# A change to a kernel

A Trainium2 kernel in raw Bass. Each change is traced through the code before it is run; then its result is given, and at the end why.

## The inputs

From the reference program:

~~~python
D_MODEL = 1024
BATCH = 1
SEQ = 256
DEPTH = 2
DEC_BATCH = 1
DEC_SEQ = 256
PAST_LEN = 128
GLA_HEADS = 4
GLA_DK = 64
GLA_DV = 128
GLA_KW = GLA_HEADS * GLA_DK
GLA_WIDTH = GLA_HEADS * GLA_DV
GLA_GATE_RANK = 16
GLA_GATE_TEMP = 16.0
GLA_CHUNK = 64
HY_WIDTH = D_MODEL - GLA_WIDTH
HY_ORDER = 2
HY_DIRS = 2
HY_SHORT = 3
HY_BANDS = 8
HY_EMB = 1 + 2 * HY_BANDS
HY_FFN = 64
HY_N_FILT = HY_ORDER * HY_DIRS * HY_WIDTH
HY_FAST_DECAY = 0.3
HY_SLOW_DECAY = 1.5
HY_DECAY_TARGET = 1e-2
D_FF = -(-8 * D_MODEL // (3 * 256)) * 256
NORM_EPS = 1e-6
IN_SIZES = (GLA_KW, GLA_KW, GLA_WIDTH, GLA_WIDTH, 2 * GLA_GATE_RANK, (HY_ORDER + 1) * HY_WIDTH)
IN_WIDTH = sum(IN_SIZES)
kernel_name = "hybrid_gla_hyena_encoder"
_drawn_inputs = setup_inputs
def setup_inputs(seed: int = 0) -> dict:
    key = jax.random.key(seed)
    keys = jax.random.split(key, 26)
    def nrm(i, shape, scale):
        return scale * jax.random.normal(keys[i], shape, jnp.float32)
    L = DEPTH
    return {
        'x_prompt': nrm(0, (BATCH, SEQ, D_MODEL), 1.0),
        'x_sample': nrm(1, (DEC_BATCH, DEC_SEQ, D_MODEL), 1.0),
        'norm_mix': 1.0 + nrm(2, (L, D_MODEL), 0.02),
        'w_in': nrm(3, (L, D_MODEL, IN_WIDTH), D_MODEL ** -0.5),
        'gla_wg_f': nrm(4, (L, GLA_GATE_RANK, GLA_KW), GLA_GATE_RANK ** -0.5),
        'gla_bg_f': nrm(5, (L, GLA_KW), 0.1),
        'gla_wg_b': nrm(6, (L, GLA_GATE_RANK, GLA_KW), GLA_GATE_RANK ** -0.5),
        'gla_bg_b': nrm(7, (L, GLA_KW), 0.1),
        'gla_norm': 1.0 + nrm(8, (L, GLA_DV), 0.02),
        'hy_conv_w': nrm(9, (L, HY_SHORT, (HY_ORDER + 1) * HY_WIDTH), 0.5),
        'hy_conv_b': nrm(10, (L, (HY_ORDER + 1) * HY_WIDTH), 0.02),
        'hy_w1': nrm(11, (L, HY_EMB, HY_FFN), HY_EMB ** -0.5),
        'hy_b1': nrm(12, (L, HY_FFN), 0.1),
        'hy_freq1': 1.0 + nrm(13, (L, HY_FFN), 0.02),
        'hy_w2': nrm(14, (L, HY_FFN, HY_FFN), HY_FFN ** -0.5),
        'hy_b2': nrm(15, (L, HY_FFN), 0.1),
        'hy_freq2': 1.0 + nrm(16, (L, HY_FFN), 0.02),
        'hy_w3': nrm(17, (L, HY_FFN, HY_N_FILT), 0.01),
        'hy_skip': nrm(18, (L, HY_ORDER, HY_WIDTH), 0.1),
        'hy_norm': 1.0 + nrm(19, (L, HY_WIDTH), 0.02),
        'w_out': nrm(20, (L, D_MODEL, D_MODEL), D_MODEL ** -0.5),
        'norm_ffn': 1.0 + nrm(21, (L, D_MODEL), 0.02),
        'w_gate': nrm(22, (L, D_MODEL, D_FF), D_MODEL ** -0.5),
        'w_up': nrm(23, (L, D_MODEL, D_FF), D_MODEL ** -0.5),
        'w_down': nrm(24, (L, D_FF, D_MODEL), D_FF ** -0.5),
        'norm_final': 1.0 + nrm(25, (D_MODEL,), 0.02),
    }
def setup_inputs(seed=0):
    import zlib
    import numpy as np
    out = dict(_drawn_inputs(seed))
    spreads = {}
    factors = {'gla_bg_f': 3.488,
     'gla_bg_b': 3.5,
     'gla_norm': 5.228,
     'hy_freq1': 3.156,
     'hy_freq2': 2.682,
     'hy_norm': 2.991,
     'norm_ffn': 2.913,
     'norm_final': 2.812}
    for name, (base, spread) in spreads.items():
        noise = np.random.default_rng([zlib.crc32(name.encode()), seed]).standard_normal(out[name].shape)
        drawn = base * np.exp(spread * noise) if base else spread * noise
        out[name] = jnp.asarray(drawn.astype(out[name].dtype))
    for name, factor in factors.items():
        out[name] = (out[name] * factor).astype(out[name].dtype)
    return out
~~~

## The kernel

This version passes the check below. Parts that the changes do not touch are left out, as marked.

~~~python
import math
from contextlib import ExitStack
import numpy as np
import concourse.bass as bass
from concourse import mybir
F32 = mybir.dt.float32
F32R = mybir.dt.float32r
U8 = mybir.dt.uint8
ALU = mybir.AluOpType
ACT = mybir.ActivationFunctionType
P = 128
D_MODEL, SEQ, NSEQ, DEPTH = 1024, 256, 2, 2
TOK = SEQ * NSEQ
HEADS, DK, DV, RANK, TEMP = 4, 64, 128, 16, 16.0
HY, ORDERS = 512, 2
EMB, FFN_HY = 17, 64
# ... lines 17 to 21 left out
TT = TOK // P
# ... lines 23 to 38 left out
START_BANKS = ((0, 1), (2, 3), (6, 7), (4, 5))
FREE_BANKS = (0, 1, 6, 7)
# ... lines 41 to 50 stand in the diff
B_AT = {(13, 0): 0, (14, 1): 1, (17, 1): 2, (18, 0): 3, (20, 0): 4, (20, 1): 5, (22, 1): 6, (23, 0): 7}
W3_AT = {(5, 0): (0, 0), (5, 1): (0, 1), (7, 1): (1, 0), (8, 0): (1, 1)}
# ... lines 53 to 72 left out
K_DFT = K_FEAT + SEQ
K_INV = K_DFT + 4 * 2 * P
K_WIN = K_INV + 4 * SEQ
# ... lines 76 to 84 left out
PLACE = {g: i for i, g in enumerate(RINGED)}
class Signal:
    def __init__(self, sem, per_layer):
        self.sem, self.per_layer = sem, per_layer
    def at(self, L, n):
        return L * self.per_layer + n
class Steps:
    def __init__(self, sem):
        self.sem, self.n = sem, 0
    def next(self):
        self.n += 1
        return self.n
def build(nc, x_d, units_d, par_d, cst_d, mask_d, gain_d, y_d):
    with ExitStack() as ctx:
        base = (nc.sbuf_base + 63) // 64 * 64
        place = [base]
        def sb(name, cols, dt=F32, at=None):
            size = cols * (1 if dt == U8 else 4)
            off = at
            if at is None:
                off = place[0]
                place[0] += (size + 31) // 32 * 32
            return nc.alloc_sbuf_tensor_at(name, [P, cols], dt, offset=off)
        def sem(name):
            return ctx.enter_context(nc.semaphore(name))
        x = sb("x", TT * D_MODEL)[:, :].rearrange("p (t d) -> p t d", t=TT)
        h_hi = sb("h_hi", KT * TOK, F32R)[:, :].rearrange("p (k t) -> p k t", k=KT)
        h_lo = sb("h_lo", KT * TOK, F32R)[:, :].rearrange("p (k t) -> p k t", k=KT)
        w_raw = sb("w_raw", RAW * 1024)[:, :].rearrange("p (r c) -> p r c", r=RAW)
# ... lines 114 to 120 stand in the diff
        gain_at = place[0]
        gain = sb("gain", D_MODEL)
# ... lines 123 to 125 left out
        oss = sb("oss", HEADS * TT)
        u_tok = sb("u_tok", 2 * HY, at=xs_at)[:, :].rearrange("p (t c) -> p t c", t=2)
        prod = sb("prod", 2 * HY, at=xs_at + 8 * HY)[:, :].rearrange("p (r c) -> p r c", r=2)
        sq = sb("sq", 2 * D_MODEL, at=xs_at)[:, :].rearrange("p (s c t) -> p s c t", s=NSEQ, c=CT)
        sg = sb("sg", 2 * TOK, at=xs_at)[:, :].rearrange("p (r t) -> p r t", r=2)
        hid = sb("hid", 2 * TOK, at=xs_at + 8 * TOK)[:, :].rearrange("p (r t) -> p r t", r=2)
        mix = place[0]
        g12 = sb("g12", 2 * HEADS * TOK)
        g1 = g12[:, 0:HEADS * TOK].rearrange("p (h t) -> p h t", h=HEADS)
        g2 = g12[:, HEADS * TOK:2 * HEADS * TOK].rearrange("p (h t) -> p h t", h=HEADS)
        w_aside = sb("w_aside", 4 * 1024, F32R, at=mix)[:, :].rearrange("p (r v c) -> p r v c", r=2, v=2)
        cum_at = place[0]
        cum = sb("cum", HEADS * TOK)[:, :].rearrange("p (h t) -> p h t", h=HEADS)
        bt = sb("bt", HEADS * TOK)[:, :].rearrange("p (h t) -> p h t", h=HEADS)
# ... lines 140 to 146 stand in the diff
        kf = sb("kf", ORDERS * COMPS * HY)[:, :].rearrange("p (o f c) -> p o f c", o=ORDERS, f=COMPS)
        u_at = place[0]
        u = sb("u", 12 * TOK)[:, :].rearrange("p (c t) -> p c t", c=12)
# ... lines 150 to 152 left out
        hid_hi = sb("hid_hi", FT * TOK, F32R, at=mix)[:, :].rearrange("p (f t) -> p f t", f=FT)
        hid_lo = sb("hid_lo", FT * TOK, F32R, at=mix + 4 * FT * TOK)[:, :].rearrange("p (f t) -> p f t", f=FT)
        net_at = u_at + 8 * 4 * TOK
        assert mix + 8 * FT * TOK <= net_at
        ab = [t.rearrange("p (t k) c -> p t k c", t=2) for t in (spec, u[:, 8:12])]
        arg = sb("arg", SEQ, at=net_at)
        turn = sb("turn", SEQ, at=net_at + 4 * SEQ)
        hid1 = sb("hid1", SEQ, at=net_at + 8 * SEQ)
        hid_a = sb("hid_a", SEQ, at=gain_at)
        hid_b = sb("hid_b", SEQ, at=gain_at + 4 * SEQ)
        glr_t = sb("glr_t", TOK, at=ring_at + 16 * TOK)
        zlog = u[:, 0:HEADS]
        zneg = v_tok.rearrange("p h t c -> p h (t c)")
        silu_r = kf[:, 0]
        rstd = kf[:, 1, 0]
        mg_hi = sb("mg_hi", HEADS * TOK, F32R, at=cum_at)[:, :].rearrange("p (k t) -> p k t", k=HEADS)
        mg_lo = sb("mg_lo", HEADS * TOK, F32R, at=cum_at + 4 * HEADS * TOK)[:, :].rearrange("p (k t) -> p k t", k=HEADS)
# ... lines 170 to 176 stand in the diff
        feat = cst[0:EMB, K_FEAT:K_FEAT + SEQ]
        skip_sel = cst[:, K_ID + SKIP_ROW:K_ID + SKIP_ROW + P]
# ... lines 179 to 181 left out
        ps = ctx.enter_context(nc.psum_tensor("ps", [P, 8, TOK], F32))
# ... lines 183 to 211 left out
        hy_rms = Signal(sem("s_hy_rms"), 1)
        osq = Signal(sem("s_osq"), 4)
# ... lines 214 to 219 stand in the diff
        ahi = Signal(sem("s_ahi"), 8)
        alo = Signal(sem("s_alo"), 8)
# ... lines 222 to 233 left out
        zmin = Signal(sem("s_zmin"), 4)
# ... lines 235 to 242 left out
        xld = Signal(sem("s_xld"), 32)
        pair = Signal(sem("s_pair"), 16)
        cross = Signal(sem("s_cross"), 4)
        big = Signal(sem("s_big"), 4)
        put = Signal(sem("s_put"), 40)
# ... lines 248 to 250 left out
        op_ = Signal(sem("s_op"), 4)
        oc = Signal(sem("s_oc"), 4)
# ... lines 253 to 262 left out
        hlo = Signal(sem("s_hlo"), FT)
        dve = Steps(sem("s_dve"))
# ... lines 265 to 275 stand in the diff
            return t.rearrange("p (n e s) -> p n e s", e=2, s=s)
        def half(n):
            return slice(HALF * n, HALF * n + HALF)
        def tok(tt):
            return slice(P * tt, P * tt + P)
        block = ctx.enter_context(nc.Block())
        @block.sync
        def _(sp):
# ... lines 284 to 292 left out
            for L in range(DEPTH):
                for n in range(UNITS):
# ... lines 295 to 297 left out
                    if L == 0 and n == 1:
                        sp.dma_start(mask_f, mask_d).then_inc(s_mask, 16)
# ... lines 300 to 317 left out
        def _(act):
            def hi_unit(g):
# ... lines 320 to 327 left out
                else:
                    act.wait_ge(pair.sem, pair.at(g // UNITS, 16))
                nc.scalar.activation(w_tile(g, 0), w_raw[:, g % RAW], ACT.Copy).then_inc(s_hi, 1)
# ... lines 331 to 340 left out
            def x_root(b, tt):
                act.wait_ge(xpre.sem, xpre.at(b, tt + 1))
                act.wait_ge(xsq.sem, xsq.at(b, 2 * tt + 2))
                nc.scalar.activation(rs[:, tt:tt + 1], ss[:, 2 * tt + 1:2 * tt + 2], ACT.Sqrt,
                                     bias=rs[:, TT + tt:TT + tt + 1], scale=1.0 / D_MODEL).then_inc(xrt.sem, 1)
            def x_round(b, tt):
                for n in range(2):
                    act.wait_ge(xt.sem, xt.at(b, 2 * tt + n + 1))
                    nc.scalar.activation(h_hi[:, 4 * n:4 * n + 4, tok(tt)],
                                         ps[:, norm_banks(b)[tt][n], :].rearrange("p (k t) -> p k t", k=4),
                                         ACT.Copy).then_inc(xhi.sem, 1)
# ... lines 352 to 372 left out
            def round_tile(L, n):
                act.wait_ge(normed.sem, normed.at(L, n + 1))
                dst, src = (mg_hi[:, n], silu_r[:, n]) if n < HEADS else (mh_hi[:, n - HEADS], u[:, 8 + n - HEADS])
                nc.scalar.activation(dst, src, ACT.Copy).then_inc(ahi.sem, 1)
            def sine_of(L, n, dst, rows):
                act.wait_ge(turned.sem, turned.at(L, n + 1))
                nc.scalar.activation(dst[0:rows, :], arg[0:rows, :], ACT.Sin).then_inc(sine.sem, 1)
# ... lines 380 to 384 left out
            def gate_logs(L):
# ... lines 386 to 389 left out
                for h in range(HEADS):
                    act.wait_ge(zabs.sem, zabs.at(L, h + 1))
                    a = acs.next()
                    nc.scalar.activation(zlog[:, h], zlog[:, h], ACT.Exp, scale=-1.0).then_inc(acs.sem, 1)
                for h in range(HEADS):
                    act.wait_ge(acs.sem, a - (HEADS - 1 - h))
                    nc.scalar.activation(zlog[:, h], zlog[:, h], ACT.Ln, bias=1.0).then_inc(zln.sem, 1)
            def shift_sums(L, h):
                act.wait_ge(scan.sem, scan.at(L, h + 1))
                b, c = (t[:, h].rearrange("p (s t) -> p s t", s=NSEQ) for t in (bt, cum))
                nc.scalar.activation(b[0:DK], c[0:DK], ACT.Copy)
                nc.scalar.activation(b[DK:P, :, 1:SEQ], c[DK:P, :, 0:SEQ - 1], ACT.Copy).then_inc(btd.sem, 1)
            def evacuate(L, t):
# ... lines 403 to 407 left out
                if kind == "glr":
                    nc.scalar.activation(glr_t[:, :], b, ACT.Copy).then_inc(glrt.sem, 1)
                elif kind == "v":
                    nc.scalar.activation(u[:, 8 + i], b, ACT.Copy).then_inc(evac.sem, 1)
# ... lines 412 to 415 left out
                else:
                    c = BRANCH[kind] + i
                    if kind == "hv":
                        act.wait_ge(scan.sem, scan.at(L, HEADS))
                    if kind == "x2":
# ... lines 421 to 458 stand in the diff
                act.wait_ge(vtp.sem, vtp.at(L, h + 1))
                if h == 0:
                    act.wait_ge(scan.sem, scan.at(L, HEADS))
                nc.scalar.activation(v_tok[:, h].rearrange("p t c -> p (t c)"), ps[:, 6 + h % 2, :],
# ... lines 463 to 471 stand in the diff
                    nc.scalar.activation(u_tok[:, t], ps[:, 6 + t, :], ACT.Copy).then_inc(utc.sem, 1)
            def hyena_square(L, s):
# ... lines 474 to 479 left out
                nc.scalar.activation(sq[:, s], u[:, 8:12, SEQ * s:SEQ * s + SEQ], ACT.Square).then_inc(sqd.sem, 1)
            norm(0, 0)
            for L in range(DEPTH):
# ... lines 483 to 490 stand in the diff
                        v_copy(L, V_AT[slot - 1, 1])
                    if (slot - 1, 1) in T_AT:
                        turn_copy(L, T_AT[slot - 1, 1])
                    for h in range(HEADS):
                        if slot == 4 * h + 5:
                            cross_level(L, h)
                        if slot == 4 * h + 6:
                            big_levels(L, h)
                        if slot == 4 * h + 9:
                            o_copy(L, h)
                    if slot == 21:
# ... lines 502 to 507 stand in the diff
                        round_tile(L, 0)
# ... lines 509 to 544 left out
                for f in range(FT):
# ... lines 546 to 553 left out
                    nc.scalar.activation(hid_hi[:, f], hid[:, f % 2], ACT.Copy).then_inc(hhi.sem, 1)
# ... lines 555 to 569 left out
        def _(pool):
# ... lines 571 to 583 left out
            def exponents(L, slot):
                hp = step_at(slot - 3)
# ... lines 586 to 590 left out
                for l in STEPS[p]:
                    s, n = LEVELS[l], lvl(h, l)
                    if n >= FACT:
                        old_h, old_l = divmod(n - FACT, len(LEVELS))
                        pool.wait_ge(pair.sem, pair.at(L, 4 * old_h + STEP_OF[old_l] + 1))
# ... lines 596 to 639 left out
        def _(v):
# ... lines 641 to 646 left out
            def x_mean(b, tt):
                v.wait_ge(xsq.sem, xsq.at(b, 2 * tt + 1))
                nc.vector.tensor_scalar(rs[:, TT + tt:TT + tt + 1], ss[:, 2 * tt:2 * tt + 1], 1.0 / D_MODEL, EPS,
                                        ALU.mult, ALU.add).then_inc(xpre.sem, 1)
# ... lines 651 to 662 left out
            def x_diagonal(b, tt):
                v.wait_ge(xrt.sem, xrt.at(b, tt + 1))
                a = dve.next()
                nc.vector.reciprocal(rs[:, tt:tt + 1], rs[:, tt:tt + 1]).then_inc(dve.sem, 1)
                v.wait_ge(dve.sem, a)
                nc.vector.tensor_scalar(diag[:, tt % 2], ident, rs[:, tt:tt + 1], None, ALU.mult).then_inc(xdg.sem, 1)
            def x_scale(b, tt):
                v.wait_ge(xrt.sem, xrt.at(b, tt + 1))
                a = dve.next()
                nc.vector.reciprocal(rs[:, tt:tt + 1], rs[:, tt:tt + 1]).then_inc(dve.sem, 1)
# ... lines 673 to 675 left out
                for n in range(2):
                    nc.vector.scalar_tensor_tensor(out=x[:, tt, half(n)], in0=x[:, tt, half(n)],
                                                   scalar=rs[:, tt:tt + 1], in1=gain[:, half(n)], op0=ALU.mult,
                                                   op1=ALU.mult).then_inc(xsd.sem, 1)
# ... lines 680 to 707 left out
            def reduce_turn(L, n, rows, bank, b, f):
# ... lines 709 to 714 left out
                nc.vector.tensor_scalar(t, ps[0:rows, bank, 0:SEQ], par[0:rows, b:b + 1], par[0:rows, f:f + 1],
                                        ALU.add, ALU.mult).then_inc(dve.sem, 1)
# ... lines 717 to 719 left out
                nc.vector.tensor_scalar(k, t, 1.0 / (2 * math.pi), magic, ALU.mult, ALU.add).then_inc(dve.sem, 1)
# ... lines 721 to 738 left out
            def window(L, o, t):
                for k in range(2):
                    n = 2 * t + k
                    v.wait_ge(abp.sem, abp.at(L, 4 * o + n + 1))
                    nc.vector.tensor_tensor(ab[o][:, t, k], ps[:, w3_bank(L, n), :], win[:, t], ALU.mult)\
                        .then_inc(abw.sem, 1)
            def gate_parts(L):
                for h in range(HEADS):
                    v.wait_ge(zabs.sem, zabs.at(L, h + 1))
                    nc.vector.tensor_scalar(zneg[:, h], ps[:, 2 + h, :], par[:, C_BG + h:C_BG + h + 1], 0.0,
                                            ALU.add, ALU.min).then_inc(zmin.sem, 1)
                nc.vector.memset(bt.rearrange("p h (s t) -> p (h s) t", s=NSEQ)[DK:P, :, 0:1], 0.0)
            def evacuate(L, t):
# ... lines 752 to 754 left out
                scale, fwd, bwd = (DK ** -0.5, g2, g1) if kind == "q" else (1.0, g1, g2)
                for n in range(2):
                    h = 2 * i + n
                    rows = slice(DK * n, DK * n + DK)
                    nc.vector.tensor_scalar(fwd[0:DK, h], b[rows], scale, None, ALU.mult)
                    last = nc.vector.tensor_scalar(bwd[DK:P, h], b[rows], scale, None, ALU.mult)
                last.then_inc(qk.sem, 1)
            def gate_sums(L, h):
                v.wait_ge(zln.sem, zln.at(L, h + 1))
                v.wait_ge(zmin.sem, zmin.at(L, h + 1))
                for s in range(NSEQ):
                    cols = slice(SEQ * s, SEQ * s + SEQ)
                    last = nc.vector.tensor_tensor_scan(cum[:, h, cols], zneg[:, h, cols], zlog[:, h, cols],
                                                        0.0, ALU.add, ALU.subtract)
                last.then_inc(scan.sem, 1)
            def scaled(L, slot):
                hp = step_at(slot - 4)
                if not hp:
                    return
                h, p = hp
                if p == 0:
                    v.wait_ge(qk.sem, qk.at(L, 3 + h // 2))
# ... lines 777 to 802 stand in the diff
                kind, i = KINDS[t]
                if kind not in BRANCH:
                    return
                c = BRANCH[kind] + i
                b = ps[:, t % 2, :].rearrange("p (s t) -> p s t", s=NSEQ)
                v.wait_ge(mid.sem, mid.at(L, CONVS[t]))
                a = dve.next()
                nc.vector.scalar_tensor_tensor(out=u_seq[:, c, :, 1:SEQ], in0=b[:, :, 0:SEQ - 1],
                                               scalar=par[:, C_CW + c:C_CW + c + 1], in1=u_seq[:, c, :, 1:SEQ],
                                               op0=ALU.mult, op1=ALU.add).then_inc(dve.sem, 1)
                v.wait_ge(dve.sem, a)
                nc.vector.scalar_tensor_tensor(out=u_seq[:, c, :, 0:SEQ - 1], in0=b[:, :, 1:SEQ],
                                               scalar=par[:, C_CW + 24 + c:C_CW + 25 + c],
                                               in1=u_seq[:, c, :, 0:SEQ - 1],
                                               op0=ALU.mult, op1=ALU.add).then_inc(conv.sem, 1)
            def products(L, n):
# ... lines 819 to 824 left out
                nc.vector.tensor_tensor(spec[:, 2 * d], ur, kr, ALU.mult)
                nc.vector.tensor_tensor(prod[:, 0], ui, ki, ALU.mult)
                nc.vector.tensor_tensor(prod[:, 1], ur, ki, ALU.mult)
                nc.vector.tensor_tensor(spec[:, 2 * d + 1], ui, kr, ALU.mult).then_inc(prd.sem, 1)
            def gating(L, n):
# ... lines 830 to 832 left out
                z = u[:, 4 * (o + 1) + 2 * b:4 * (o + 1) + 2 * b + 2, SEQ * s:SEQ * s + SEQ]
                nc.vector.tensor_tensor(z, ps[:, 6 + b, :].rearrange("p (c t) -> p c t", c=2), z, ALU.mult)\
# ... lines 835 to 841 stand in the diff
                v.wait_ge(evac.sem, evac.at(L, EVACS[U_OUT - HEADS + h]))
                nc.vector.scalar_tensor_tensor(out=silu_r[:, h], in0=ps[:, 2 + h, :], scalar=par[:, C_GN:C_GN + 1],
                                               in1=silu_r[:, h], op0=ALU.mult, op1=ALU.mult).then_inc(normed.sem, 1)
            norm(0)
            v.wait_ge(s_mask, 16)
            nc.vector.tensor_copy(mask.rearrange("p l d c -> p (l d c)"), mask_f).then_inc(s_pre0, 1)
            v.wait_ge(s_pre0, 1)
            v.wait_ge(s_par, 16)
            for L in range(DEPTH):
                for slot in range(U_OUT):
# ... lines 852 to 858 left out
                        products(L, D_AT[slot - 1, 1])
                    if slot:
# ... lines 861 to 868 stand in the diff
                        gate_sums(L, 0)
                    if KINDS[slot][0] in ("q", "k"):
# ... lines 871 to 882 left out
                    if slot == 21:
                        v.wait_ge(osum.sem, osum.at(L, HEADS))
                        nc.vector.tensor_scalar(oss[:, :], oss[:, :], 1.0 / DV, EPS, ALU.mult, ALU.add)\
# ... lines 886 to 899 stand in the diff
                        o_gate(L, 2)
                    if (slot, 0) in D_AT:
# ... lines 902 to 906 left out
                nc.vector.tensor_scalar(rstd, ps[:, 6, :], 1.0 / HY, EPS, ALU.mult, ALU.add).then_inc(hy_ms.sem, 1)
                v.wait_ge(hy_ms.sem, hy_ms.at(L, 1))
                nc.vector.reciprocal(rstd, rstd).then_inc(hy_inv.sem, 1)
                v.wait_ge(hy_rms.sem, hy_rms.at(L, 1))
                for c in range(CT):
                    nc.vector.scalar_tensor_tensor(out=u[:, 8 + c], in0=u[:, 8 + c],
                                                   scalar=par[:, C_HN + c:C_HN + c + 1], in1=rstd,
                                                   op0=ALU.mult, op1=ALU.mult).then_inc(normed.sem, 1)
                norm(2 * L + 1)
                for f in range(FT):
# ... lines 917 to 920 left out
                    nc.vector.tensor_tensor(hid[:, f % 2], ps[:, 3 + 2 * (f % 2), :], sg[:, f % 2], ALU.mult)\
# ... lines 922 to 941 left out
        def _(pe):
# ... lines 943 to 947 left out
            def rows(banks, g, act_hi, act_lo, start, stop):
# ... lines 949 to 955 left out
            def first_unit(b, g, bank, n):
                pe.wait_ge(s_lo, g + 1)
                cols = slice(SEQ * n, SEQ * n + SEQ)
# ... lines 959 to 1018 left out
            def level_step(L, h, p):
                pe.wait_ge(xld.sem, xld.at(L, lvl(h, STEPS[p][-1]) + 1))
                ways = [slice(DK * way, DK * way + DK) for way in range(2)]
                if p == 0:
                    if h == 0:
                        pe.wait_ge(zmin.sem, zmin.at(L, HEADS))
                    else:
                        pe.wait_ge(put.sem, put.at(L, 10 * h))
                    xl = ring[:, lvl(h, 0) % FACT]
                    for q in range(NSEQ):
# ... lines 1029 to 1072 stand in the diff
                pe.wait_ge(evac.sem, evac.at(L, EVACS[t]))
                if h == 0:
# ... lines 1075 to 1082 left out
            def attend(L, h):
                pe.wait_ge(nearc.sem, nearc.at(L, h + 1))
                pe.wait_ge(cross.sem, cross.at(L, h + 1))
                pe.wait_ge(vtc.sem, vtc.at(L, h + 1))
# ... lines 1087 to 1093 stand in the diff
            def turn_o(L, h):
                pe.wait_ge(osc.sem, osc.at(L, h + 1))
                for n in range(TT):
                    last = nc.tensor.transpose(ps[:, 2 + h, P * n:P * n + P], v_tok[:, h, n], ident)
                last.then_inc(otp.sem, 1)
            def turn_tokens(L, i):
# ... lines 1100 to 1109 left out
                for t in range(2):
                    for c in range(CT):
                        last = nc.tensor.transpose(ps[:, 6 + t, P * c:P * c + P],
                                                   u[:, 4 * o + c, SEQ * s + P * t:SEQ * s + P * t + P], ident)
# ... lines 1114 to 1127 left out
            def back(L, n):
# ... lines 1129 to 1134 left out
                for c in range(2):
                    for f in range(COMPS):
                        last = nc.tensor.matmul(ps[:, 6 + b, SEQ * c:SEQ * c + SEQ],
# ... lines 1138 to 1140 left out
            def sum_square(L, s):
                pe.wait_ge(sqd.sem, sqd.at(L, s + 1))
                pe.wait_ge(gated.sem, gated.at(L, 7))
                for c in range(CT):
                    last = nc.tensor.matmul(ps[:, 6, SEQ * s:SEQ * s + SEQ], ones[:, :], sq[:, s, c],
                                            start=c == 0, stop=c == CT - 1)
# ... lines 1147 to 1158 stand in the diff
                elif slot == 1:
                    low_rank_gates(L)
# ... lines 1161 to 1185 left out
            for L in range(DEPTH):
# ... lines 1187 to 1285 left out
                for tt in range(TT):
                    for f in range(FT - GROUP, FT):
# ... lines 1288 to 1291 left out
                        last = rows(DOWN_BANKS[tt], g, hid_hi[:, f, tok(tt)], hid_lo[:, f, tok(tt)], False,
# ... lines 1293 to 1303 left out
def constants():
    t = np.arange(SEQ)
    n = 2 * SEQ
    def angle(f):
        return np.pi * ((t[:, None] * (2 * f[None, :] + 1)) % (2 * n)) / n
    f = np.arange(P)
    dft = np.stack([np.cos(angle(f)), -np.sin(angle(f)), np.cos(angle(f + P)), -np.sin(angle(f + P))])
# ... lines 1311 to 1313 left out
    pos = np.linspace(0.0, 1.0, SEQ, dtype=np.float32)
    w = (np.float32(2.0 * math.pi / SEQ) * np.arange(SEQ, dtype=np.float32))[:, None]
    bands = np.linspace(1e-4, 7.0, 8, dtype=np.float32)
    feats = np.concatenate([pos[:, None], np.cos(bands * w), -np.sin(bands * w)], axis=-1)
    slow, fast = math.log(1e-2) / 1.5, math.log(1e-2) / 0.3
    deltas = np.abs(np.linspace(slow, fast, HY, dtype=np.float32))
    win = np.exp(-pos[:, None] * deltas).reshape(2, P, HY).transpose(1, 0, 2).reshape(P, -1)
# ... lines 1321 to 1328 stand in the diff
        masks[:, l, 1] = same & (j // s % 2 == 1) & (i // s % 2 == 0)
    return cst, masks.reshape(P, -1)
def columns(v):
    return v.reshape(-1, P).T
def pack_units(a, L):
    def tiles(w):
        return w.reshape(KT, P, -1, P).transpose(2, 1, 0, 3).reshape(-1, P, KT * P)
    w_in = a["w_in"][L]
    first = {"q": 0, "k": 256, "v": 512, "r": 1024, "hv": 1568, "x1": 2080, "x2": 2592}
    cols = [np.tile(w_in[:, 1536:1568], (1, 4)) if kind == "glr" else w_in[:, first[kind] + P * i:first[kind] + P * i + P]
            for kind, i in KINDS]
    gate, up = tiles(a["w_gate"][L]), tiles(a["w_up"][L])
    return np.concatenate([
        tiles(np.concatenate(cols, axis=1)), a["w_out"][L].reshape(KT, P, D_MODEL),
        np.stack([gate, up], axis=1).reshape(-1, P, KT * P), a["w_down"][L].reshape(FT, P, D_MODEL),
    ])
def pack_par(a, L):
    par = np.zeros((P, N_PAR), np.float32)
# ... lines 1347 to 1350 left out
    for h in range(HEADS):
        k = slice(DK * h, DK * h + DK)
# ... lines 1353 to 1359 left out
    for d in range(2):
        rows = slice(FFN_HY * d, FFN_HY * (d + 1))
        par[rows, C_B2] = a["hy_b2"][L]
# ... lines 1363 to 1368 left out
def kernel(**inputs):
# ... lines 1370 to 1373 left out
    cst, masks = constants()
# ... lines 1375 to 1391 left out
~~~

## The check

Each version is built for the chip and then run in the instruction-level simulator with its race detector on. The run must end, and the outputs must be finite and agree with the reference within bounds. A version can fail by a data race, a semaphore race, a deadlock, NaN or inf, wrong values, a read of memory that it has not written, or a refusal by the build. The simulator fills memory that was never written with NaN and refuses most reads of bytes that still belong to an earlier tile. The race detector takes semaphore waits and drains, with what follows from them, as order. Queue order serves between TensorE's matmuls and transposes, except in the row-tile case below; on another engine it does not order a compute instruction's write after an earlier compute instruction's read, whatever the distance. It also counts as data races, when nothing orders them, two engines on one PSUM bank and 32-partition quadrant, reads included; two matmuls from different row tiles of one tiling mode into one bank and quadrant; and two Pool instructions in which different Q7 cores both read or both write the same 16 partitions, the cores being counted from each operand's start partition. A wait on an engine's compute instruction covers its earlier compute instructions. Most reads of SBUF or PSUM bytes last written under another tensor's name are refused, padding included.

## Change 1, to the kernel above

~~~diff
--- before.py
+++ after.py
@@ -41,10 +41,12 @@
 LEVELS = (128, 64, 32, 16, 8, 4, 2, 1)
 MASKED = (16, 8, 4, 2, 1)
 BLOCK = 64
-STEPS = ((0,), (1, 2, 3), (4, 5), (6, 7))
-STEP_OF = (0, 1, 1, 1, 2, 2, 3, 3)
+NEAR = 2 * MASKED[0]
+STEPS = ((0,), (1, 2), (3, 4, 5), (6, 7))
+STEP_OF = (0, 1, 1, 2, 2, 2, 3, 3)
+PUTS = (0, 0, 0, 6)
 FACT = 6
-LA, LC = 2, 4
+LA, FB = 2, 4
 V_AT = {(7, 0): 0, (11, 1): 1, (16, 0): 2, (17, 0): 3}
 T_AT = {(10, 0): 0, (12, 0): 1, (16, 1): 2, (19, 1): 3}
 D_AT = {(10, 1): 0, (11, 0): 1, (15, 0): 2, (15, 1): 3, (18, 1): 4, (19, 0): 5, (21, 0): 6, (21, 1): 7}
@@ -114,7 +116,7 @@
         w_hi = sb("w_hi", RING * 1024, F32R)[:, :].rearrange("p (r c) -> p r c", r=RING)
         w_lo = sb("w_lo", RING * 1024, F32R)[:, :].rearrange("p (r c) -> p r c", r=RING)
         cst = sb("cst", N_CST)
-        mask = sb("mask", 2 * len(MASKED) * BLOCK, U8)[:, :].rearrange("p (l d c) -> p l d c", l=len(MASKED), d=2)
+        mask = sb("mask", 2 * len(MASKED) * NEAR, U8)[:, :].rearrange("p (l d c) -> p l d c", l=len(MASKED), d=2)
         par = sb("par", N_PAR)
         xs_at = place[0]
         xs = sb("xs", 2 * D_MODEL)[:, :].rearrange("p (r d) -> p r d", r=2)
@@ -140,7 +142,7 @@
         ring_at = place[0]
         ring = sb("ring", FACT * TOK)[:, :].rearrange("p (r t) -> p r t", r=FACT)
         amat = sb("amat", 4 * SEQ)[:, :].rearrange("p (k s j i) -> p k s j i", k=2, s=NSEQ, j=2)
-        near = sb("near", TT * BLOCK)[:, :].rearrange("p (n c) -> p n c", n=TT)
+        near = sb("near", TT * NEAR)[:, :].rearrange("p (n c) -> p n c", n=TT)
         vt_at = place[0]
         v_tok = sb("v_tok", HEADS * TOK)[:, :].rearrange("p (h t c) -> p h t c", h=HEADS, t=TT)
         kf_at = place[0]
@@ -170,7 +172,7 @@
         mh_hi = sb("mh_hi", CT * TOK, F32R, at=ring_at)[:, :].rearrange("p (k t) -> p k t", k=CT)
         mh_lo = sb("mh_lo", CT * TOK, F32R, at=ring_at + 4 * CT * TOK)[:, :].rearrange("p (k t) -> p k t", k=CT)
         assert ring_at + 8 * CT * TOK <= vt_at
-        mask_f = sb("mask_f", 2 * len(MASKED) * BLOCK, at=vt_at)[:, :]
+        mask_f = sb("mask_f", 2 * len(MASKED) * NEAR, at=vt_at)[:, :]
         diag = sb("diag", 2 * P, at=vt_at + 12 * TOK)[:, :].rearrange("p (r t) -> p r t", r=2)
         u_seq = u.rearrange("p c (s t) -> p c s t", s=NSEQ)
         ident = cst[:, K_ID:K_ID + P]
@@ -214,6 +216,7 @@
         osum = Signal(sem("s_osum"), 4)
         o_ms = Signal(sem("s_o_ms"), 1)
         o_rms = Signal(sem("s_o_rms"), 1)
+        o_inv = Signal(sem("s_o_inv"), 1)
         osc = Signal(sem("s_osc"), 4)
         otp = Signal(sem("s_otp"), 4)
         normed = Signal(sem("s_normed"), 8)
@@ -265,11 +268,13 @@
         acs = Steps(sem("s_acs"))
         def lvl(h, l):
             return h * len(LEVELS) + l
-        def level_bank(l):
-            return LA if l in STEPS[2] else LC
         def level_cols(l):
-            n = int(l == STEPS[STEP_OF[l]][-1] and l > 3)
-            return slice(SEQ * n, SEQ * n + SEQ)
+            at = TT * NEAR * (l - STEPS[STEP_OF[l]][0])
+            return slice(at, at + TT * NEAR)
+        def pairs(h, s):
+            first = g1[:, h]
+            return bass.AP(first.tensor, first.offset,
+                           [list(first.ap[0]), [2 * s, TOK // (2 * s)], [HEADS * TOK + s, 2], [1, s]])
         def step_at(n):
             return divmod(n, len(STEPS)) if 0 <= n < HEADS * len(STEPS) else None
         def split(t, s):
@@ -421,38 +426,44 @@
                         act.wait_ge(vtp.sem, vtp.at(L, HEADS))
                     nc.scalar.activation(u[:, c], b, ACT.Identity, bias=par[:, C_CB + c:C_CB + c + 1],
                                          scale=par[:, C_CW + 12 + c:C_CW + 13 + c]).then_inc(mid.sem, 1)
-            def factors(L, slot):
+            def factors(L, slot, late):
                 hp = step_at(slot - 4)
                 if hp:
-                    for l in STEPS[hp[1]]:
+                    for l in STEPS[hp[1]][2:] if late else STEPS[hp[1]][:2]:
                         n = lvl(hp[0], l)
                         act.wait_ge(expo.sem, expo.at(L, n + 1))
-                        nc.scalar.activation(ring[:, n % FACT], ring[:, n % FACT], ACT.Exp,
+                        if n < 2:
+                            act.wait_ge(zmin.sem, zmin.at(L, HEADS))
+                        else:
+                            act.wait_ge(xld.sem, xld.at(L, n - 1))
+                        nc.scalar.activation(ps[:, FB + n % 2, :], ring[:, n % FACT], ACT.Exp,
                                              scale=1.0 / TEMP).then_inc(fact.sem, 1)
             def cross_level(L, h):
                 act.wait_ge(pair.sem, pair.at(L, 4 * h + 1))
                 if h:
                     act.wait_ge(op_.sem, op_.at(L, h))
-                nc.scalar.activation(amat[:, 1, :, 0], ps[:, LC, 0:SEQ].rearrange("p (s i) -> p s i", s=NSEQ), ACT.Copy)
-                nc.scalar.activation(amat[:, 1, :, 1], ps[:, LC + 1, 0:SEQ].rearrange("p (s i) -> p s i", s=NSEQ),
+                nc.scalar.activation(amat[:, 1, :, 0], ps[:, LA, 0:SEQ].rearrange("p (s i) -> p s i", s=NSEQ), ACT.Copy)
+                nc.scalar.activation(amat[:, 1, :, 1], ps[:, LA + 1, 0:SEQ].rearrange("p (s i) -> p s i", s=NSEQ),
                                      ACT.Copy).then_inc(cross.sem, 1)
             def big_levels(L, h):
                 act.wait_ge(pair.sem, pair.at(L, 4 * h + 2))
-                a = acs.next()
                 tiles = amat[:, 0].rearrange("p s j i -> p (s j) i")
-                forward, backward = (ps[:, LA + way, :].rearrange("p (l n c) -> p l n c", l=2, n=TT) for way in range(2))
-                nc.scalar.activation(near, forward[:, 0], ACT.Copy).then_inc(acs.sem, 1)
-                nc.scalar.activation(tiles[0:BLOCK, :, BLOCK:P], forward[0:BLOCK, 1], ACT.Copy)
-                nc.scalar.activation(tiles[BLOCK:P, :, 0:BLOCK], backward[BLOCK:P, 1], ACT.Copy)
-                act.wait_ge(acs.sem, a)
-                for rows in (slice(32, 64), slice(96, P)):
-                    last = nc.scalar.activation(near[rows, :, 0:32], backward[rows, 0, :, 0:32], ACT.Copy)
+                ways = [ps[:, LA + way, :] for way in range(2)]
+                nc.scalar.activation(near, ways[0][:, 0:TT * NEAR].rearrange("p (n c) -> p n c", n=TT), ACT.Copy)
+                for way in range(2):
+                    j, i = BLOCK * way, BLOCK * (1 - way)
+                    wide = ways[way][:, SEQ:2 * SEQ].rearrange("p (n c) -> p n c", n=TT)
+                    nc.scalar.activation(tiles[j:j + BLOCK, :, i:i + BLOCK], wide[j:j + BLOCK], ACT.Copy)
+                    for m in (0, BLOCK):
+                        j, i = m + NEAR * way, m + NEAR * (1 - way)
+                        narrow = ways[way][:, TT * NEAR:SEQ].rearrange("p (n c) -> p n c", n=TT)
+                        last = nc.scalar.activation(tiles[j:j + NEAR, :, i:i + NEAR], narrow[j:j + NEAR], ACT.Copy)
                 last.then_inc(big.sem, 1)
             def near_copy(L, h):
                 act.wait_ge(put.sem, put.at(L, 10 * h + 10))
                 tiles = amat[:, 0].rearrange("p s j i -> p (s j) i")
-                for e in range(2):
-                    rows = slice(BLOCK * e, BLOCK * e + BLOCK)
+                for e in range(0, P, NEAR):
+                    rows = slice(e, e + NEAR)
                     last = nc.scalar.activation(tiles[rows, :, rows], near[rows], ACT.Copy)
                 last.then_inc(nearc.sem, 1)
             def v_copy(L, h):
@@ -463,9 +474,11 @@
                                      ACT.Copy).then_inc(vtc.sem, 1)
             def o_copy(L, h):
                 act.wait_ge(op_.sem, op_.at(L, h + 1))
-                nc.scalar.activation(v_tok[:, h].rearrange("p t c -> p (t c)"), ps[:, LA, :], ACT.Copy)\
-                    .then_inc(oc.sem, 1)
-                nc.scalar.activation(ps[:, LA, :], ps[:, LA, :], ACT.Square).then_inc(osq.sem, 1)
+                if h + 1 < HEADS:
+                    act.wait_ge(pair.sem, pair.at(L, 4 * h + 5))
+                o = ps[:, LA:LA + 2, SEQ:2 * SEQ]
+                nc.scalar.activation(v_tok[:, h].rearrange("p (b t) c -> p b (t c)", b=2), o, ACT.Copy).then_inc(oc.sem, 1)
+                nc.scalar.activation(o, o, ACT.Square).then_inc(osq.sem, 1)
             def turn_copy(L, i):
                 for t in range(2):
                     act.wait_ge(utp.sem, utp.at(L, 2 * i + t + 1))
@@ -483,8 +496,9 @@
                 for slot in range(U_OUT):
                     if L == 0 and (slot - 1, 1) in S_AT[L]:
                         filter_copy(L, *S_AT[L][slot - 1, 1])
-                    factors(L, slot)
+                    factors(L, slot, False)
                     hi_unit(L * UNITS + slot + 2)
+                    factors(L, slot, True)
                     if L == 0 and slot == 1:
                         sine_of(L, 0, hid1, FFN_HY)
                     if (slot - 1, 1) in V_AT:
@@ -502,6 +516,12 @@
                         act.wait_ge(o_ms.sem, o_ms.at(L, 1))
                         nc.scalar.activation(oss[:, :], oss[:, :], ACT.Sqrt).then_inc(o_rms.sem, 1)
                     if slot == 22:
+                        act.wait_ge(o_inv.sem, o_inv.at(L, 1))
+                        for h in range(HEADS):
+                            for n in range(TT):
+                                k = TT * h + n
+                                last = nc.scalar.activation(v_tok[:, h, n], v_tok[:, h, n], ACT.Copy, scale=oss[:, k:k + 1])
+                            last.then_inc(osc.sem, 1)
                         hyena_square(L, 0)
                     if slot == 24:
                         hyena_square(L, 1)
@@ -777,26 +797,24 @@
                 for l in STEPS[p]:
                     s, n = LEVELS[l], lvl(h, l)
                     v.wait_ge(fact.sem, fact.at(L, n + 1))
-                    f = split(ring[:, n % FACT], s)
-                    nc.vector.tensor_tensor(f[:, :, 0], split(g1[:, h], s)[:, :, 0], f[:, :, 0], ALU.mult)
-                    nc.vector.tensor_tensor(f[:, :, 1], split(g2[:, h], s)[:, :, 1], f[:, :, 1], ALU.mult)\
-                        .then_inc(xld.sem, 1)
+                    nc.vector.tensor_tensor(split(ring[:, n % FACT], s), pairs(h, s), split(ps[:, FB + n % 2, :], s),
+                                            ALU.mult).then_inc(xld.sem, 1)
             def put_levels(L, slot):
                 hp = step_at(slot - 5)
-                if not hp or hp[1] == 0:
+                if not hp or hp[1] < 2:
                     return
                 h, p = hp
                 v.wait_ge(pair.sem, pair.at(L, 4 * h + p + 1))
-                if p == 1:
+                if p == 2:
                     v.wait_ge(big.sem, big.at(L, h + 1))
-                done = 10 * h + (0, 0, 2, 6)[p]
-                for l in (3,) if p == 1 else STEPS[p]:
+                done = 10 * h + PUTS[p]
+                for l in STEPS[p]:
                     for way in range(2):
                         if done:
                             v.wait_ge(put.sem, put.at(L, done))
                         nc.vector.copy_predicated(
-                            near, mask[:, l - 3, way].unsqueeze(1).to_broadcast([P, TT, BLOCK]),
-                            ps[:, level_bank(l) + way, level_cols(l)].rearrange("p (n c) -> p n c", n=TT))\
+                            near, mask[:, l - 3, way].unsqueeze(1).to_broadcast([P, TT, NEAR]),
+                            ps[:, LA + way, level_cols(l)].rearrange("p (n c) -> p n c", n=TT))\
                             .then_inc(put.sem, 1)
                         done += 1
             def short_conv(L, t):
@@ -835,7 +853,8 @@
                     .then_inc(gated.sem, 1)
             def o_sum(L, h):
                 v.wait_ge(osq.sem, osq.at(L, h + 1))
-                nc.vector.tensor_reduce(oss[:, TT * h:TT * h + TT], ps[:, LA, :].rearrange("p (t c) -> p t c", t=TT),
+                nc.vector.tensor_reduce(oss[:, TT * h:TT * h + TT].rearrange("p (b t) -> p b t", b=2),
+                                        ps[:, LA:LA + 2, SEQ:2 * SEQ].rearrange("p b (t c) -> p b t c", t=2),
                                         mybir.AxisListType.X, ALU.add).then_inc(osum.sem, 1)
             def o_gate(L, h):
                 v.wait_ge(otp.sem, otp.at(L, h + 1))
@@ -861,8 +880,8 @@
                         short_conv(L, slot - 1)
                     if (slot - 1, 1) in B_AT:
                         gating(L, B_AT[slot - 1, 1])
+                    put_levels(L, slot)
                     scaled(L, slot)
-                    put_levels(L, slot)
                     if slot == 1:
                         gate_parts(L)
                     if slot == 2:
@@ -886,14 +905,7 @@
                             .then_inc(o_ms.sem, 1)
                     if slot == 22:
                         v.wait_ge(o_rms.sem, o_rms.at(L, 1))
-                        a = dve.next()
-                        nc.vector.reciprocal(oss[:, :], oss[:, :]).then_inc(dve.sem, 1)
-                        v.wait_ge(dve.sem, a)
-                        for h in range(HEADS):
-                            nc.vector.tensor_tensor(
-                                v_tok[:, h], v_tok[:, h],
-                                oss[:, TT * h:TT * h + TT].unsqueeze(2).to_broadcast([P, TT, DV]),
-                                ALU.mult).then_inc(osc.sem, 1)
+                        nc.vector.reciprocal(oss[:, :], oss[:, :]).then_inc(o_inv.sem, 1)
                     if slot == 24:
                         o_gate(L, 0)
                         o_gate(L, 1)
@@ -1029,44 +1041,43 @@
                         low, up = slice(SEQ * q, SEQ * q + P), slice(SEQ * q + P, SEQ * q + SEQ)
                         for way, rows in enumerate(ways):
                             j, i = (low, up) if way == 0 else (up, low)
-                            last = nc.tensor.matmul(ps[:, LC + way, P * q:P * q + P], xl[rows, j], xl[rows, i],
+                            last = nc.tensor.matmul(ps[:, LA + way, P * q:P * q + P], xl[rows, j], xl[rows, i],
                                                     start=True, stop=True)
                     last.then_inc(pair.sem, 1)
                     return
                 if p == 1:
                     if h:
                         pe.wait_ge(osum.sem, osum.at(L, h))
+                    pe.wait_ge(cross.sem, cross.at(L, h + 1))
                     for n in range(TT):
-                        for e in range(2):
-                            cols = slice(P * n + BLOCK * e, P * n + BLOCK * e + BLOCK)
-                            nc.tensor.matmul(ps[BLOCK * e:BLOCK * e + BLOCK, LA, BLOCK * n:BLOCK * n + BLOCK],
-                                             g1[:, h, cols], g2[:, h, cols], start=True, stop=True)
-                    for l in (1, 2):
+                        for e in range(0, P, NEAR):
+                            cols = slice(P * n + e, P * n + e + NEAR)
+                            nc.tensor.matmul(ps[e:e + NEAR, LA, NEAR * n:NEAR * n + NEAR], g1[:, h, cols], g2[:, h, cols],
+                                             start=True, stop=True)
+                    for l in STEPS[p]:
                         s, xl = LEVELS[l], ring[:, lvl(h, l) % FACT]
                         for n in range(TT):
                             for m in range(P // (2 * s)):
                                 low, up = P * n + 2 * s * m, P * n + 2 * s * m + s
+                                col = SEQ + s * n if l == 1 else TT * NEAR + s * n
                                 for way, rows in enumerate(ways):
                                     j, i = (low, up) if way == 0 else (up, low)
-                                    col = BLOCK * n + (SEQ if l == 1 else i % BLOCK)
-                                    nc.tensor.matmul(ps[j % P:j % P + s, LA + way, col:col + s], xl[rows, j:j + s],
-                                                     xl[rows, i:i + s], start=True, stop=True)
-                    pe.wait_ge(cross.sem, cross.at(L, h + 1))
+                                    last = nc.tensor.matmul(ps[j % P:j % P + s, LA + way, col:col + s],
+                                                            xl[rows, j:j + s], xl[rows, i:i + s], start=True, stop=True)
                 else:
                     if p == 2:
                         pe.wait_ge(big.sem, big.at(L, h + 1))
                     else:
-                        pe.wait_ge(put.sem, put.at(L, 10 * h + 2))
-                for l in (3,) if p == 1 else STEPS[p]:
-                    xl = ring[:, lvl(h, l) % FACT]
-                    for n in range(TT):
-                        for e in range(2):
-                            cols = slice(P * n + BLOCK * e, P * n + BLOCK * e + BLOCK)
-                            at = level_cols(l).start + BLOCK * n
-                            for way, rows in enumerate(ways):
-                                last = nc.tensor.matmul(
-                                    ps[BLOCK * e:BLOCK * e + BLOCK, level_bank(l) + way, at:at + BLOCK],
-                                    xl[rows, cols], xl[rows, cols], start=True, stop=True)
+                        pe.wait_ge(put.sem, put.at(L, 10 * h + PUTS[p]))
+                    for l in STEPS[p]:
+                        xl = ring[:, lvl(h, l) % FACT]
+                        for n in range(TT):
+                            for e in range(0, P, NEAR):
+                                cols = slice(P * n + e, P * n + e + NEAR)
+                                at = level_cols(l).start + NEAR * n
+                                for way, rows in enumerate(ways):
+                                    last = nc.tensor.matmul(ps[e:e + NEAR, LA + way, at:at + NEAR], xl[rows, cols],
+                                                            xl[rows, cols], start=True, stop=True)
                 last.then_inc(pair.sem, 1)
             def turn_v(L, h):
                 t = KINDS.index(("v", h))
@@ -1087,7 +1098,7 @@
                 for s in range(NSEQ):
                     for i in range(2):
                         for j in range(2):
-                            last = nc.tensor.matmul(ps[:, LA, P * (2 * s + i):P * (2 * s + i) + P],
+                            last = nc.tensor.matmul(ps[:, LA + s, SEQ + P * i:SEQ + P * i + P],
                                                     amat[:, int(i != j), s, j], v_tok[:, h, 2 * s + j],
                                                     start=j == 0, stop=j == 1)
                 last.then_inc(op_.sem, 1)
@@ -1147,12 +1158,12 @@
                 last.then_inc(stat.sem, 1)
             def side(L, slot, at):
                 if at == 1:
+                    for h in range(HEADS):
+                        if slot == 4 * h + 8:
+                            attend(L, h)
                     hp = step_at(slot - 4)
                     if hp:
                         level_step(L, *hp)
-                    for h in range(HEADS):
-                        if slot == 4 * h + 8:
-                            attend(L, h)
                     if slot == 22:
                         turn_o(L, 0)
                         turn_o(L, 1)
@@ -1321,8 +1332,8 @@
     mid = np.zeros((P, SEQ))
     mid[:EMB] = feats.T
     cst = np.concatenate([np.eye(P, P + P // 2), mid, dft, back, win], axis=1).astype(np.float32)
-    masks = np.zeros((P, len(MASKED), 2, BLOCK), np.float32)
-    j, i = np.meshgrid(np.arange(P) % BLOCK, np.arange(BLOCK), indexing="ij")
+    masks = np.zeros((P, len(MASKED), 2, NEAR), np.float32)
+    j, i = np.meshgrid(np.arange(P) % NEAR, np.arange(NEAR), indexing="ij")
     for l, s in enumerate(MASKED):
         same = j // (2 * s) == i // (2 * s)
         masks[:, l, 0] = same & (j // s % 2 == 0) & (i // s % 2 == 1)
~~~

### Trace

1. Hunks in diff order.
- Constants: STEPS becomes ((0,),(1,2),(3,4,5),(6,7)), NEAR=32, PUTS=(0,0,0,6), LA=2. LC is gone and FB=4 is new.
- `mask`, `near`, `mask_f` shrink from 64 to 32 columns.
- New semaphore `o_inv`, one increment per layer.
- `level_cols` gives 128-column windows; `pairs` is a hand-built AP over g12.
- `factors`: Exp goes from `ring` to PSUM bank 4+n%2, with new zmin/xld waits, split into early and late calls.
- `cross_level` now reads banks 2,3 columns 0..255, where it read 4,5. `big_levels` and `near_copy` are rebuilt on banks 2,3 and 32-row blocks.
- `o_copy` and Square use banks 2,3 columns 256..511 and wait for pair 4h+5.
- ACT slot 22 does the head scaling and increments osc.
- `scaled` is one tensor_tensor from g12 and bank 4/5. `put_levels` runs for p 2 and 3 only, before `scaled`.
- `o_sum` reads banks 2,3; DVE's slot 22 keeps only the reciprocal.
- `level_step`, `attend`: banks 2,3. `side` issues attend before level_step. The host masks are 32 wide.

2. Does `pairs` name the right bytes? g1[:,h] starts at 512h inside `g12`; the up half is at HEADS*TOK + s = 2048+s, which is g2's up half. For h=3 the last element is 1536+2048+511 = 4095 of 4096. At s=1 the dims are [2,256],[2049,2],[1,1]: three free dims. One input is in PSUM, the other in SBUF, as VectorE requires. Bytes keep the name g12.

3. Is bank 4+n%2 reused safely? Level n waits `xld.at(L, n - 1)`, so level n-2, the last user of that bank, has been read. n=0,1 wait `zmin` 4, which follows the gate reads of banks 2..5 (gate_parts waits zabs first). V writes ring[n%6] after `fact` n+1, hence after ACT's read. Pool refills a slot after `pair` of level n-6: n=11 needs level 5, step 2, PE slot 6. These hold.

4. Can the late factor stall? At slot 6, n=5 waits xld 4, level 3 scaled by V in slot 6, which needs fact 4, issued by ACT earlier in that slot. V's put_levels at slot 6 is (0,1) and returns. At slot 7 it waits pair 3 and big 1, both from slot 6. At slot 10, n=13 waits xld 12, level 11, likewise. No cycle among the printed lines.

5. Put counts: levels 3,4,5 give 6 puts, levels 6,7 give 4, 10 per head. p=2 starts at 10h and p=3 at 10h+6; PE p=3 waits 10h+6. near_copy waits 10h+10. All agree.

6. PE columns. p=0: way bank, 0..255. p=1: direct products bank 2 at 0..127, level 2 at 128..255, level 1 at 256..511. p=2: 0, 128, 256. Way 0 always goes to bank 2 and way 1 to bank 3, so the two 64-row tiles never meet in one bank. big_levels: wide rows 0:64 go to columns 64:128 and mirrored; narrow rows 0:32 and 64:96 (way 0), 32:64 and 96:128 (way 1) match `j % P`. The 32-blocks left over come from `near`. Masks of s=16..1 cover everything off the diagonal there. Values look right.

7. Are near and amat overwritten too early? big_levels(1) waits pair 6. PE issued that after attend(0), which waited nearc 1. The ACT read of `near` and the PE reads of amat are both covered.

8. Slot 22: ACT waits o_inv, which V increments after o_rms from ACT slot 21. v_tok's own writes precede Square, whose osq reached V through osum, so ACT's read of v_tok is ordered. osc gets four increments. The removed dve step and acs step each lose both their `next` and their increment.

9. Who touches banks 2 and 3 around slot 9? PE slot 8: attend(0) waits nearc 1 (after all puts) and writes columns 256..511 of banks 2,3; then level_step(1,0) writes columns 0..255, pair 5. ACT slot 9 runs `for h in range(HEADS)`: h=0 matches `slot == 4 * h + 9`, so o_copy(0): op_ 1, pair 5, copy, then Square with osq 1. Next, h=1 matches `slot == 4 * h + 5`, so cross_level(1): it waits pair 5 and op_ 1, both already met, then copies `ps[:, LA, 0:SEQ]` and `ps[:, LA + 1, 0:SEQ]`.

10. V's o_sum(0) waits `osq.at(L, 1)` and reads `ps[:, LA:LA + 2, SEQ:2 * SEQ]`. Does anything order it against cross_level(1)?
- o_sum before cross: that needs ACT to wait osum or a later VectorE compute increment, or a wait on something that itself waited for one of these. The first PE wait on osum 1 is step (1,1), later.
- cross before o_sum: osq 1 is on Square, issued before cross. A wait on it covers earlier ACT work only.

11. Could o_sum be called late enough for another wait to help? Its call is in left-out lines. But at slot 21 V waits osum 4 for head 3, whose o_copy is at ACT slot 21; the increment must be issued before that wait on the same queue. That fits a call in slot 4h+9, after `scaled`. The fact waits in V slot 9 meet ACT instructions issued before o_copy(0). For h=0 only a call delayed to slot 10's waits would cover cross_level(1). The printed slot-21 wait speaks against such a delay.

12. Different columns do not help: the Trainium skill's PSUM page says two engines on one bank and 32-partition quadrant collide, ScalarE read with VectorE read included, even at disjoint columns. Both accesses here span all 128 partitions of banks 2 and 3. Before the change cross_level read banks 4,5 and o_sum bank 2, so the overlap is new. It recurs for heads 1 and 2, and in layer 1.

13. Remaining places. PE step (h,1) waits osum h and cross h+1, so PE joins neither read. turn_o waits osc, which follows all readers of banks 2..5. `mask_f` takes 1280 bytes at vt_at, short of `diag` at +6144.

14. Weighing: addressing, counts and semaphore progress hold. The one fault is the unordered pair o_sum(h) and cross_level(h+1) on banks 2 and 3, first met in layer 0, slot 9, before any output exists. The forecast is a data race by PSUM bank conflict. The remaining doubt is o_sum's unprinted call site.

Verdict before the run: it fails with a data race (chance of passing: 9 in 100).

### Result

The version failed with a data race.

~~~text
PsumBankConflict: PSUM bank conflict (core 0): DVE READ(ps) and the earlier Activation READ(ps) both use PSUM bank 2, partitions 0-31, and nothing orders them: the earlier instruction is Activation instruction #93 and engine DVE is only synchronized with Activation instructions through #92.
Prior Instruction I-724 : ACT Activation wait:S[s_op]>=1 out=[dt.float32@amat_74_set+512:[[1024, 128], [256, 2], [1, 128]]] in=[dt.float32@ps_set+1024:[[4096, 128], [1, 256]], 0, 1, 0] func=ActivationFunctionType.Copy 
Current Instruction I-3218 : DVE TensorReduce wait:S[s_osq]>=1 out=[dt.float32@oss_63_set:[[16, 128], [1, 4]]] in=[dt.float32@ps_set+1280:[[4096, 128], [512, 2], [128, 2], [1, 128]]] op=AluOpType.add axis=AxisListType.X  update:S[s_osum]++1
Prior Instruction Traceback:
  File 
~~~

## Trying a fix

Steps 9 to 12 found this fault. DVE I-3218, `o_sum(0)`, waits `s_osq` >= 1, which covers Activation through #92. I-724, #93, is the first copy of `cross_level(1)`, on bank 2 beside it. `o_sum` must also wait for that head's `cross`, which ACT issues right after Square.

~~~diff
--- before.py
+++ after.py
@@ -854,4 +854,6 @@
             def o_sum(L, h):
                 v.wait_ge(osq.sem, osq.at(L, h + 1))
+                if h + 1 < HEADS:
+                    v.wait_ge(cross.sem, cross.at(L, h + 2))
                 nc.vector.tensor_reduce(oss[:, TT * h:TT * h + TT].rearrange("p (b t) -> p b t", b=2),
                                         ps[:, LA:LA + 2, SEQ:2 * SEQ].rearrange("p b (t c) -> p b t c", t=2),
~~~

The count `cross.at(L, h + 2)` covers both copies of `cross_level(h + 1)`, on banks 2 and 3. Their waits, `pair` 4h+5 and `op_` h+1, are already met by `o_copy(h)`, so no cycle appears. The next ACT access, `big_levels(h + 1)`, follows a PE step that waits for `osum`. The last head has no next cross and skips the wait. What remains is a later fault that the first one hid, in left-out lines or in the rebuilt copies. Chance of passing: 83 in 100.

The patched version passed the check.

The run confirms that the added wait closes the reported pair and that no later fault was hidden in this check; the patched version was not run on a chip. It cures the fault by real order, and gives up the overlap of `o_sum(h)` with the two copies of `cross_level(h + 1)`. "must also wait" is too strong: a wait for `osum` in `cross_level` would also order the pair, likely without a cycle, untested. The try's claim that no cycle appears also rested on the unprinted call site of `o_sum`; the patched run, which ended, settles it for this program.

## Why change 1 failed

The rule that decides the case is in the check's list and on the Trainium skill's PSUM page: two engines in one bank and 32-partition quadrant can collide when nothing orders them, reads and disjoint columns included. Before the change the cross copies read banks 4 and 5 through `LC`, while `o_sum` read bank 2, so separate banks protected them without a wait. A chip would be exposed too, with `PSUM_COLLISION` and mostly wrong read data when the reads overlap in time.

The trace in hindsight. The forecast was right. Steps 9, 10 and 12 decided it, and they hold. Step 11 rested on left-out lines for the call site of `o_sum`; the result settles that no wait covered the copy before it. Its claim that only a call delayed to slot 10's waits would help cannot be checked fully, since the waits and slots of `short_conv` are partly unprinted. The recurrence for heads 1 and 2 and in layer 1 was not shown by the failing run, which stopped at the first pair. The patched version supports steps 2 to 8 in the simulator.

To carry over. When a change moves PSUM accesses of different engines, reads or writes, into the same bank and 32-partition quadrant, check, for each semaphore one engine waits on, which accesses of the other engine are issued after that increment, following the loop order within a slot and ignoring that the columns differ. Each of those needs something that orders the two, in either direction, such as another wait or a place ahead of that increment, or else separate banks.
